# A change to a kernel

A Trainium2 kernel in Tile. Each change is traced through the code before it is run; then its result is given, and at the end why.

## The inputs

From the reference program:

~~~python
D_MODEL = 2048
BATCH = 1
SEQ = 256
DEPTH = 1
EPS = 1e-6
SSD_WIDTH = D_MODEL // 2
SSD_HEAD_DIM = 64
SSD_HEADS = SSD_WIDTH // SSD_HEAD_DIM
SSD_GROUPS = 2
SSD_STATE = 128
SSD_CONV = 4
SSD_CHUNK = 128
ATT_WIDTH = D_MODEL - SSD_WIDTH
ATT_HEAD_DIM = 128
ATT_HEADS = ATT_WIDTH // ATT_HEAD_DIM
ATT_KV_HEADS = 4
IDX_HEADS = 16
IDX_HEAD_DIM = 64
IDX_TOPK_MAX = 256
Q_BLOCK = 128
D_FF = 4 * D_MODEL
MIX_WIDTH = SSD_WIDTH + ATT_WIDTH
DT_COL_SCALE = 0.1
N_Z = SSD_WIDTH
N_BC = SSD_GROUPS * SSD_STATE
CONV_CH = SSD_WIDTH + 2 * N_BC
N_DT = SSD_HEADS
N_Q = ATT_HEADS * ATT_HEAD_DIM
N_KV = ATT_KV_HEADS * ATT_HEAD_DIM
N_QI = IDX_HEADS * IDX_HEAD_DIM
N_KI = IDX_HEAD_DIM
N_WI = IDX_HEADS
IN_SIZES = (N_Z, CONV_CH, N_DT, N_Q, N_KV, N_KV, N_QI, N_KI, N_WI)
IN_WIDTH = N_Z + CONV_CH + N_DT + N_Q + 2 * N_KV + N_QI + N_KI + N_WI
kernel_name = "hymba_ssd_dsa_hybrid"
_drawn_inputs = setup_inputs
def setup_inputs(seed: int = 0) -> dict:
    key = jax.random.key(seed)
    ks = jax.random.split(key, 20)
    f32 = jnp.float32
    nrm = lambda k, shape, s: jax.random.normal(k, shape, f32) * s
    gain = lambda k, shape: 1.0 + 0.02 * jax.random.normal(k, shape, f32)
    x = jax.random.normal(ks[0], (BATCH, SEQ, D_MODEL), f32)
    col_scale = jnp.ones((IN_WIDTH,), f32).at[N_Z + CONV_CH:N_Z + CONV_CH + N_DT].set(DT_COL_SCALE)
    w_in = nrm(ks[1], (DEPTH, D_MODEL, IN_WIDTH), D_MODEL ** -0.5) * col_scale
    conv_w = nrm(ks[2], (DEPTH, SSD_CONV, CONV_CH), SSD_CONV ** -0.5)
    conv_b = nrm(ks[3], (DEPTH, CONV_CH), 0.01)
    u = jax.random.uniform(ks[4], (DEPTH, SSD_HEADS), f32)
    dt0 = jnp.exp(u * (jnp.log(0.1) - jnp.log(0.001)) + jnp.log(0.001))
    dt_bias = dt0 + jnp.log(-jnp.expm1(-dt0))
    a_log = jnp.log(jax.random.uniform(ks[5], (DEPTH, SSD_HEADS), f32, 1.0, 16.0))
    d_skip = 1.0 + 0.1 * jax.random.normal(ks[6], (DEPTH, SSD_HEADS), f32)
    return {
        "x": x,
        "g_mix": gain(ks[7], (DEPTH, D_MODEL)),
        "w_in": w_in,
        "conv_w": conv_w,
        "conv_b": conv_b,
        "dt_bias": dt_bias,
        "a_log": a_log,
        "d_skip": d_skip,
        "g_ssd": gain(ks[8], (DEPTH, SSD_WIDTH)),
        "g_q": gain(ks[9], (DEPTH, ATT_HEAD_DIM)),
        "g_k": gain(ks[10], (DEPTH, ATT_HEAD_DIM)),
        "g_kidx": gain(ks[11], (DEPTH, IDX_HEAD_DIM)),
        "w_out": nrm(ks[12], (DEPTH, MIX_WIDTH, D_MODEL), MIX_WIDTH ** -0.5),
        "g_mlp": gain(ks[13], (DEPTH, D_MODEL)),
        "w_up": nrm(ks[14], (DEPTH, D_MODEL, D_FF), D_MODEL ** -0.5),
        "w_down": nrm(ks[15], (DEPTH, D_FF, D_MODEL), D_FF ** -0.5),
    }
def setup_inputs(seed=0):
    import zlib
    import numpy as np
    out = dict(_drawn_inputs(seed))
    spreads = {}
    factors = {'conv_b': 7.509, 'g_ssd': 4.752, 'g_q': 8.0, 'g_k': 8.0, 'g_kidx': 4.74, 'g_mlp': 3.415}
    for name, (base, spread) in spreads.items():
        noise = np.random.default_rng([zlib.crc32(name.encode()), seed]).standard_normal(out[name].shape)
        drawn = base * np.exp(spread * noise) if base else spread * noise
        out[name] = __import__('jax').numpy.asarray(drawn.astype(out[name].dtype))
    for name, factor in factors.items():
        out[name] = (out[name] * factor).astype(out[name].dtype)
    return out
~~~

## The kernel

This version passes the check below. Parts that the changes do not touch are left out, as marked.

~~~python
from contextlib import ExitStack, nullcontext
import numpy as np
import concourse.bass as bass
import concourse.tile as tile
from concourse import mybir
from concourse._compat import with_exitstack
F32 = mybir.dt.float32
F32R = mybir.dt.float32r
I32 = mybir.dt.int32
AF = mybir.ActivationFunctionType
OP = mybir.AluOpType
AX = mybir.AxisListType
P = 128
D = 2048
T = 256
NB = T // P
KT = D // P
DFF = 8192
EPS = 1e-6
NEG = -3.0e38
TAKEN = -3.4e38
MASKED = -1.0e30
TOPK = 64
HP = 600
WARM = 9
WB = 6
RB = 5
WIDE_R = 3
SPARE = 64
SHIFT = 16
SHIFT_W = 32
RUN = 4
STEP = 16
CUTS = {0: 320, 5: 144, 8: 160, 13: 160, 16: 160}
FIRST_W = 32
PARTS = (0, 11, 22, 32)
STEPS = (("SPSPSSPSSPP", "PSSPSPSSPSP"), ("SPSPSSPSSPP", "PSSPSPSSPSP"), ("SPSSPSPSPP", "PSSPSPSSPP"))
TAGS = (("mid", "acc"), ("acc", "mid"), ("mid", "acc"))
UP = ("acc", "mid", "acc")
RING = 16
LATE_DVE = 0.2
FITS = 0.1
MARGIN = 1.0
A11, A21, A12, A22 = range(4)
S1, S2, S4 = 4, 5, 6
S3 = 1
P1, M6, E, F = range(4)
Z0, XBC0, DT0, Q0, K0, V0, QI0, KI0, WI0, END = (
    0, 1024, 2560, 2576, 3600, 4112, 4624, 5648, 5712, 5728)
M0W = 304
IN_BLOCKS = [
    ("k", [(K0, V0)]),
    ("m0", [(KI0, END), (DT0, Q0), (V0, V0 + 208)]),
    ("qi", [(QI0, KI0)]),
    ("xbc", [(XBC0, DT0)]),
    ("m1", [(V0 + 208, QI0)]),
    ("q0", [(Q0, Q0 + 512)]),
    ("q1", [(Q0 + 512, K0)]),
    ("z0", [(Z0, Z0 + 512)]),
    ("z1", [(Z0 + 512, XBC0)]),
]
PAIRED = ("qi", "xbc")
VC = {}
_at = 0
for _n, _w in (("g_mix", 16), ("conv_w", 48), ("conv_b", 12), ("g_ssd", 8), ("g_mlp", 16), ("g_q", 1), ("g_k", 1), ("g_ki", 1)):
    VC[_n] = _at
    _at += _w
NVC = _at
VR = {}
_at = 0
for _n, _w in (("dt_bias", 16), ("a_log", 16), ("d_skip", 16)):
    VR[_n] = _at
    _at += _w
NVR = _at
@with_exitstack
def hymba_kernel(ctx: ExitStack, tc: tile.TileContext, x_first, xn, xt, w_in, w_out, w_up, w_down, vrow, out):
    nc = tc.nc
    ctx.enter_context(tc.manual_schedule(engines={nc.tensor.engine}))
    keep = ctx.enter_context(tc.tile_pool(name="keep", bufs=1))
    small = ctx.enter_context(tc.tile_pool(name="small", bufs=2))
    ps = ctx.enter_context(tc.tile_pool(name="ps", bufs=4, space=bass.MemoryType.PSUM))
    mid_stack = ExitStack()
    consts = mid_stack.enter_context(tc.tile_pool(name="consts", bufs=1))
    wts = mid_stack.enter_context(tc.tile_pool(name="wts", bufs=1))
    mid = mid_stack.enter_context(tc.tile_pool(name="mid", bufs=1))
    u4 = dict(tag="u4", bufs=6)
    u2 = dict(tag="u2", bufs=6)
    Y = dict(k=20, q=8, cb=11, pv=3, gate0=10, gate1=7, res=3, rr=16, conv=9, sc=2, dec=3, y=3)
    tasks = []
    done = set()
    def advance(t):
        try:
            t[1] = next(t[0])
        except StopIteration:
            tasks.remove(t)
            done.add(t[2])
    def spawn(task, name):
        tasks.append([task, 0, name])
        advance(tasks[-1])
    def step():
        for t in list(tasks):
            if isinstance(t[1], int) and t[1] > 0:
                t[1] -= 1
            elif not isinstance(t[1], str) or t[1] in done:
                advance(t)
    def need(name):
        while name not in done:
            step()
    def vcp(name, i=0):
        return vc[:, VC[name] + i:VC[name] + i + 1]
    def operands(src, n, load=None, shift=0, parts=2):
        pitch = (n + 63) // 64 * 64
        with tc.high_priority(offset=HP):
            raw = wts.tile([P, parts, pitch], F32, name="raw", tag="raw", bufs=RB)
            both = wts.tile([P, 2 * parts * pitch + SPARE], F32R, name="w2", tag="w2", bufs=WB)
            hi, lo = (both[:, shift + i * parts * pitch:shift + (i + 1) * parts * pitch]
                      .rearrange("p (k c) -> p k c", k=parts)[:, :, :n] for i in range(2))
            src = src.rearrange("p (k c) -> p k c", k=parts)
            step = parts if load is None else 1
            for i in range(0, parts, step):
                s = slice(i, i + step)
                nc.sync.dma_start(raw[:, s, :n], src[:, s])
                if load is not None:
                    load()
                nc.scalar.copy(hi[:, s], raw[:, s, :n])
                nc.vector.tensor_tensor(lo[:, s], raw[:, s, :n], hi[:, s].bitcast(F32), op=OP.subtract)
        return hi, lo
    other = []
    def interrupted(kind):
        yes = any(o != kind for o in other)
        other.clear()
        return yes
    def mp(name):
        other.append(name)
        return ps.tile([P, 512], F32, name=name, tag="mid")
    def accumulator(tag="acc"):
        return ps.tile([P, 512], F32, name="acc", tag=tag)
    def walk(a):
        return a.rearrange("p (c k i) -> p k c i", k=STEP // RUN, i=RUN)
    def product(src, n, left, load=None):
        acc = [accumulator(), accumulator()]
        cut = interrupted("product") and n == 512
        for kt in range(KT):
            if kt % 2 == 0:
                hi, lo = operands(src[kt // 2], n, load, SHIFT)
            wh, wl = hi[:, kt % 2], lo[:, kt % 2]
            ah, al = left(kt)
            for b in range(NB):
                s = slice(b * P, (b + 1) * P)
                three(acc[b][:, :n], ah[:, s], al[:, s], wh, wl, kt == 0, kt == KT - 1,
                      320 if cut and kt == b == 0 else None)
            step()
        other.append("product")
        return acc
    def three(out, ah, al, wh, wl, first, last, cut=None):
        go = walk if out.shape[-1] != 256 else (lambda a: a)
        at = [0, cut, out.shape[-1]] if cut else [0, out.shape[-1]]
        for i, j in zip(at, at[1:]):
            nc.tensor.matmul(go(out[:, i:j]), ah, go(wh[:, i:j]), start=first and i == 0, stop=False,
                             skip_group_check=True)
        nc.tensor.matmul(go(out), al, go(wh), start=False, stop=False, skip_group_check=True)
        nc.tensor.matmul(go(out), ah, go(wl), start=False, stop=last, skip_group_check=True)
    def product_t(src, right):
        acc = accumulator().rearrange("p (c t) -> p c t", c=2)
        for i in range(4):
            hi, lo = operands(src[i], 1024, shift=SHIFT, parts=1)
            c = i % 2
            for k in range(8):
                kt = 8 * (i // 2) + k
                x = right(kt)
                s = slice(k * P, (k + 1) * P)
                todo = [(hi, 0, 0, T), (lo, 0, 0, T), (hi, 0, T, T)]
                if interrupted("narrow"):
                    todo[:1] = [(hi, 0, 0, P), (hi, P, P, T - P)]
                for j, (w, at, fr, n) in enumerate(todo):
                    nc.tensor.matmul(acc[:, c, at:at + n], w[:, 0, s], x[:, fr:fr + n], start=(i + k + j == 0),
                                     stop=(i >= 2 and k == 7 and j == len(todo) - 1), skip_group_check=True)
                if k % 4 == 3:
                    step()
        other.append("narrow")
        return acc
    def product_w(src, right):
        acc = [accumulator(), accumulator()]
        n = 8
        for at in range(0, KT, n):
            for c, out in enumerate(acc):
                hi, lo = operands(src[c][:, at * P:(at + n) * P], P, shift=SHIFT_W, parts=n)
                for k in range(n):
                    x = right(at + k)
                    todo = [(hi, 0, 2 * T), (lo, 0, T)]
                    if interrupted("wide"):
                        todo[:1] = [(hi, 0, FIRST_W), (hi, FIRST_W, 2 * T - FIRST_W)]
                    for j, (w, fr, m) in enumerate(todo):
                        nc.tensor.matmul(walk(out[:, fr:fr + m]), w[:, k], walk(x[:, fr:fr + m]),
                                         start=(at + k + j == 0), stop=(at + k == KT - 1 and j == len(todo) - 1),
                                         skip_group_check=True)
                    if k % 4 == 3:
                        step()
        other.append("wide")
        return acc
    ones = consts.tile([P, P], F32, name="ones")
    nc.gpsimd.memset(ones, 1.0)
    warm = small.tile([P, 1], F32, name="warm")
    nc.scalar.activation(warm, ones[:, :1], AF.Exp)
    pt = ps.tile([P, 512], F32, name="ps_w", tag="mid")
    for i in range(WARM):
        nc.tensor.matmul(pt[:, :P], ones, ones, start=True, stop=True)
    xv = keep.tile([P, T + NVC], F32, name="xv")
    vc = xv[:, T:]
    keep.tile([P, 48], F32, name="gap0")
    hx = keep.tile([P, KT, 2 * T], F32R, name="hx")
    keep.tile([P, 16], F32, name="gap1")
    room = keep.tile([P, 4096], F32, name="room", tag="xr")
    x_done = []
    n_done = []
    ss1 = keep.tile([P, NB, 4], F32, name="ss1")
    halves = [slice(0, 256), slice(256, 512)]
    def load_x(kt):
        if kt == 0:
            nc.sync.dma_start(xv, x_first)
            x_done.append(xv)
        elif kt == 1:
            x_done.append(mid.tile([P, 2, T], F32, name="xT", **u4)[:, 0])
            nc.sync.dma_start(x_done[1], xt[:, 1, :])
        else:
            both = mid.tile([P, 2, T], F32, name="xT", **u4)
            nc.sync.dma_start(both, xt[:, kt:kt + 2, :])
            x_done.extend(both[:, i] for i in range(2))
    def cast_x(kt, first):
        xT = x_done[kt][:, :T]
        if kt == 0:
            hi, raw = first
            nc.vector.tensor_scalar(hx[:, kt, :T], xT, vcp("g_mix", kt), None, op0=OP.mult)
            nc.scalar.copy(hi[:, 0, halves[0]], raw[:, 0, halves[0]])
            nc.vector.tensor_copy(hi[:, 0, halves[1]], raw[:, 0, halves[1]])
        else:
            nc.scalar.activation(hx[:, kt, :T], xT, AF.Copy, scale=vcp("g_mix", kt))
        nc.vector.scalar_tensor_tensor(hx[:, kt, T:], xT, vcp("g_mix", kt), hx[:, kt, :T].bitcast(F32),
                                       op0=OP.mult, op1=OP.subtract)
    def load_n(j):
        n_done.append(mid.tile([P, NB, 512], F32, name="xrow", **u4))
        nc.sync.dma_start(n_done[j], xn[:, :, 512 * j:512 * j + 512])
    def square_n(j):
        for b in range(NB):
            nc.scalar.activation(n_done[j][:, b, :], n_done[j][:, b, :], AF.Square, accum_out=ss1[:, b, j:j + 1])
    def h_left(kt):
        return hx[:, kt, :T], hx[:, kt, T:]
# ... lines 248 to 253 left out
    def in_block(name, load=None):
        o, n = in_off[name]
        src = w_in[o:o + n * D].rearrange("(g p c) -> g p c", g=8, p=P)
        return product(src, n, h_left, load)
    def first_blocks():
# ... lines 259 to 261 left out
        for kt in range(KT):
            if kt % 2 == 0:
                with tc.high_priority(offset=HP):
                    tiles = []
                    for src, n in zip(srcs, (512, M0W)):
                        pitch = (n + 63) // 64 * 64
                        raw = wts.tile([P, 2, pitch], F32, name="raw", tag="raw", bufs=RB)
                        both = wts.tile([P, 4 * pitch + SPARE], F32R, name="w2", tag="w2", bufs=WB)
# ... lines 270 to 310 left out
    def in_pair(name, i):
        o = in_off[name][0] + i * 256 * D
        return product_t(w_in[o:o + 256 * D].rearrange("(h p c) -> h p c", h=4, p=P), lambda kt: hx[:, kt, :])
    first_of_all = tc.high_priority()
    first_of_all.__enter__()
    jp = consts.tile([P, P], I32, name="jp")
    nc.gpsimd.iota(jp, pattern=[[1, P]], base=0, channel_multiplier=-1)
    ident = consts.tile([P, P], F32, name="ident")
    nc.vector.tensor_scalar(ident, jp, 0.0, None, op0=OP.is_equal)
    le = consts.tile([P, P], F32, name="le")
    nc.vector.tensor_scalar(le, jp, 0.0, None, op0=OP.is_ge)
    gt = consts.tile([P, P], F32, name="gt")
    nc.vector.tensor_scalar(gt, jp, 0.0, None, op0=OP.is_lt)
    gtr = consts.tile([P, P], F32R, name="gtr")
    nc.vector.tensor_copy(gtr, gt)
    neg = consts.tile([P, T], F32, name="neg")
# ... lines 327 to 329 left out
    def rsqrt(dst, src, scale, name, v=nc.vector):
        shape = list(src.shape)
        h = small.tile(shape, F32, name=f"rx_{name}", tag="rx")
        v.tensor_scalar(h, src, 0.5 * scale, 0.5 * EPS, op0=OP.mult, op1=OP.add)
        y = small.tile(shape, I32, name=f"ry_{name}", tag="ry")
        v.tensor_scalar(y, h.bitcast(I32), -0.5, float(0x5F3759DF - (1 << 22) - (1 << 31)), op0=OP.mult, op1=OP.add)
        yf = y.bitcast(F32)
        t = small.tile(shape, F32, name=f"rt_{name}", tag="rt")
# ... lines 338 to 342 left out
    rstd = keep.tile([P, NB], F32, name="rstd")
    rrow = mid.tile([P, T], F32, name="rrow")
    vr = keep.tile([P, 48], F32, name="vr")
    def stats():
        nc.sync.dma_start(vr, vrow)
        sst1 = small.tile([P, NB], F32, name="sst1", tag="sst1")
# ... lines 349 to 351 left out
        dg = mid.tile([P, NB, P], F32, name="dg", **u2)
# ... lines 353 to 359 left out
    def evac(dst, src, b):
        nc.scalar.activation(dst, src, AF.Copy, scale=rstd[:, b:b + 1])
# ... lines 362 to 364 left out
    def transposes(src, n, name):
        pt = mp(f"pt_{name}")
        for i in range(n):
            nc.tensor.transpose(pt[:, i * P:(i + 1) * P], src[:, i * P:(i + 1) * P], ident)
        return pt
    def head_norm(acc, dst, gain, name):
        if name[0] != "k":
            yield "rstd"
        s4 = small.tile([P, NB, 4], F32, name="s4", tag="s4")
        r4 = small.tile([P, NB, 4], F32, name="r4", tag="r4")
        src = []
        for b in range(NB):
            t = mid.tile([P, 512], F32, name="qn", **u2)
# ... lines 378 to 382 left out
            sq = mid.tile([P, 512], F32, name="sq", **u2)
# ... lines 384 to 400 left out
    sm = [mid.tile([P, 96], F32, name=f"sm{b}") for b in range(NB)]
    kss = keep.tile([P, NB], F32, name="kss")
    krs = keep.tile([P, NB], F32, name="krs")
    kih = mid.tile([P, T], F32R, name="kih")
    kil = mid.tile([P, 2, T], F32R, name="kil")
    qis = []
    wis = mid.tile([P, NB, 16], F32, name="wis")
    def index_keys():
        for b in range(NB):
            j = small.tile([P, 64], F32, name="kj", tag="kj")
# ... lines 411 to 413 left out
        for b in range(NB):
            kd.append(mid.tile([P, 2, 64], F32, name=f"kd{b}", **u2))
# ... lines 416 to 428 left out
    def index_queries(acc):
        st = mid.tile([P, 4, T], F32R, name="qis", **u4)
        qis.append(st)
        s4 = st.rearrange("p (c r) t -> p c r t", r=2)
        for i in range(2):
            s, o = slice(64 * i, 64 * i + 64), slice(64 - 64 * i, 128 - 64 * i)
            nc.scalar.copy(s4[s, :, i, :], acc[s])
            nc.vector.tensor_tensor(s4[o, :, i, :], acc[s], s4[s, :, i, :].bitcast(F32), op=OP.subtract)
    def row(n, w=16):
        return vr[:, VR[n]:VR[n] + w]
    dt = mid.tile([P, NB, 16], F32, name="dt")
    adt = mid.tile([P, NB, 16], F32, name="adt")
    adh = mid.tile([P, NB, 16], F32R, name="adh")
    adl = mid.tile([P, NB, 16], F32R, name="adl")
    dst_ = mid.tile([P, 16], F32, name="dstate")
    eac = mid.tile([P, 16], F32, name="eac")
    def rates():
        ea = mid.tile([P, 16], F32, name="ea")
        nc.scalar.activation(ea, row("a_log"), AF.Exp)
        e = mid.tile([P, NB, 16], F32, name="sp_e")
        for b in range(NB):
            nc.vector.tensor_tensor(dt[:, b, :], sm[b][:, 80:96], row("dt_bias"), op=OP.add)
        na = mid.tile([P, NB, 16], F32, name="sp_a")
        nc.vector.scalar_tensor_tensor(na, dt, -1.0, dt, op0=OP.mult, op1=OP.max)
        nc.scalar.activation(e, na, AF.Exp, scale=-1.0)
        s = mid.tile([P, NB, 16], F32, name="sp_s")
# ... lines 455 to 457 left out
        u = mid.tile([P, NB, 16], F32, name="sp_u")
        nc.vector.tensor_tensor(u, s, s, op=OP.mult)
        pl = mid.tile([P, NB, 16], F32, name="sp_p")
# ... lines 461 to 476 left out
    amask = mid.tile([P, NB, T], F32, name="amask")
    def choose(b):
        nk = (b + 1) * P
        sc = mid.tile([P, T], F32, name=f"sc{b}", tag="sc", bufs=2)
        first = True
        for g in range(4):
# ... lines 483 to 487 left out
            for r in range(2):
                rl = mid.tile([P, 2, T], F32, name="rl", **u2)
# ... lines 490 to 498 left out
        for it in range(TOPK // 8):
            m8 = small.tile([P, 8], F32, name="m8", tag="m8")
# ... lines 501 to 505 left out
    def index():
        yield "index_keys"
        yield 5
        yield from choose(0)
        yield from choose(1)
    xs = mid.tile([P, NB, 1024], F32, name="xs")
    bc = mid.tile([P, 4, T], F32, name="bc")
    hd = lambda t: t.rearrange("p (h d) -> p h d", d=64)
    def conv(acc, i):
        pad = mid.tile([P, 2, T + 3], F32, name="pad", tag="pad", bufs=2)
        nc.gpsimd.memset(pad[:, :, :3], 0.0)
        nc.vector.tensor_tensor(pad[:, :, 3:], acc, rrow[:, None, :].to_broadcast([P, 2, T]), op=OP.mult)
        o = mid.tile([P, 2, T], F32, name="xc", **u2) if i < 4 else bc[:, 2 * (i - 4):2 * (i - 4) + 2, :]
# ... lines 519 to 536 left out
    bn = mid.tile([P, T], F32, name="bn")
    cbm = mid.tile([P, NB, 2, P], F32, name="cbm")
    def inputs():
        yield "conv3"
        xdd[0] = mid.tile([P, 1024], F32, name="xdd", **u4)
        nc.vector.tensor_tensor(hd(xdd[0]), hd(xdt[:, 0, :]), dst_[:, :, None].to_broadcast([P, 16, 64]), op=OP.mult)
    def states():
# ... lines 544 to 558 left out
        state = mid.tile([P, 1024], F32, name="state", **u4)
# ... lines 560 to 565 left out
    def ssd(c, g):
        m = []
        for q in range(2):
            h0 = 8 * g + 4 * q
            vvs = []
            for a in (adh, adl):
                vvs.append(mid.tile([P, 4, P], F32R, name="vv", tag="vv", bufs=4))
# ... lines 573 to 578 left out
            mt = mid.tile([P, 4, P], F32, name="mt", **u2)
# ... lines 580 to 590 left out
        if c == 1:
            pt = mp("ps_yo")
            nc.tensor.matmul(pt, bc[:, 2 + g, P:], xdd[1][:, 512 * g:512 * g + 512], start=True, stop=True)
            t = mid.tile([P, 512], F32, name="yo", **u2)
# ... lines 595 to 597 left out
    def ssd_all():
        yield "states"
        yield 2
        for g in range(2):
            for c in range(NB):
                yield from ssd(c, g)
            done.add(f"ssd{g}")
    yah = mid.tile([P, 8, T], F32R, name="yah")
    yal = mid.tile([P, 8, T], F32R, name="yal")
    def split(hi, lo, k0, b, pt):
        p3 = pt.rearrange("p (k t) -> p k t", k=4)
        s = slice(b * P, (b + 1) * P)
        nc.scalar.copy(hi[:, k0:k0 + 4, s], p3)
        nc.vector.tensor_tensor(lo[:, k0:k0 + 4, s], p3, hi[:, k0:k0 + 4, s].bitcast(F32), op=OP.subtract)
    def attend(hp, b, qT):
        nk = (b + 1) * P
        L = mid.tile([P, 4, T], F32, name=f"L{b}", **u4)
        mx = small.tile([P, 4], F32, name="mx", tag="mx")
        sm4 = small.tile([P, 4], F32, name="sm4", tag="sm4")
# ... lines 617 to 632 left out
        for kb in range(b + 1):
            t = mid.tile([P, 512], F32, name=f"pT{b}{kb}", **u2)
# ... lines 635 to 647 left out
    def attention(hp, acc):
        q = [mid.tile([P, 4, P], F32, name=f"qT{hp}{b}", tag="qT", bufs=3) for b in range(NB)]
        yield from head_norm(acc, q, vcp("g_q"), f"q{hp}")
        yield "k"
        yield "index"
        yield 2
        for b in (1, 0):
            spawn(attend(hp, b, q[b]), f"att{hp}{b}")
            yield 3
# ... lines 657 to 671 left out
    def gate(g, acc):
        s2 = small.tile([P, NB], F32, name="s2", tag="s2")
        r2 = small.tile([P, NB], F32, name="r2", tag="r2")
        zs = []
        for b in range(NB):
            zs.append(mid.tile([P, 512], F32, name="zs", **u2))
# ... lines 678 to 680 left out
        for b in range(NB):
            nc.vector.tensor_tensor(rows[b], rows[b], zs[b], op=OP.mult)
            j = mid.tile([P, 512], F32, name="zj", **u2)
            nc.scalar.activation(j, rows[b], AF.Square, accum_out=s2[:, b:b + 1])
        rsqrt(r2, s2, 1.0 / 512, f"z{g}", nc.vector)
        hi = mid.tile([P, 4, T], F32R, name="ysh", **u4)
        lo = mid.tile([P, 4, T], F32R, name="ysl", **u4)
# ... lines 688 to 694 left out
    def run():
# ... lines 696 to 733 left out
        xr = keep.tile([P, NB, D], F32, name="xr", tag="xr")
        for j in range(4):
            nc.sync.dma_start(xr[:, :, 512 * j:512 * j + 512], xn[:, :, 512 * j:512 * j + 512])
        def y_left(kt):
            if kt < 8:
                return yah[:, kt, :], yal[:, kt, :]
            need(f"gate{kt // 4 - 2}")
            hi, lo = ys[kt // 4 - 2]
            return hi[:, kt % 4, :], lo[:, kt % 4, :]
        ss2 = keep.tile([P, NB, 4], F32, name="ss2")
        box = []
        def squares(j, rows, junk):
            for b in range(NB):
                nc.scalar.activation(junk[b], rows[b], AF.Square, accum_out=ss2[:, b, j:j + 1])
        def residual(j, acc):
# ... lines 749 to 754 left out
            if not box:
                box.append(keep.tile([P, KT, 2 * T], F32R, name="x2x", tag="hx"))
            yield from split_rows(rows, box[0][:, :, :T], box[0][:, :, T:], 4 * j, lambda kt: vcp("g_mlp", kt),
                                  urgent)
            if j < 3:
                squares(j, rows, [mid.tile([P, 512], F32, name="junk2", **u2) for _ in range(NB)])
# ... lines 761 to 764 left out
    def x2(kt):
        if kt >= KT - 4:
            need("res3")
        return box[0][:, kt, :]
# ... lines 769 to 771 left out
    sst = keep.tile([P, NB], F32, name="sst")
    rs2 = keep.tile([P, NB], F32, name="rs2")
    factors = keep.tile([P, 2 * NB], F32, name="rs4")
    rs4, mean2 = (factors[:, i * NB:(i + 1) * NB] for i in range(2))
    def row_factors(junk):
        squares(3, [xr[:, b, 1536:] for b in range(NB)], junk)
        nc.vector.tensor_reduce(out=sst, in_=ss2, axis=AX.X, op=OP.add)
        rsqrt(rs2, sst, 1.0 / D, "x2")
        nc.vector.tensor_tensor(rs4, rs2, rs2, op=OP.mult)
        nc.vector.tensor_scalar(mean2, sst, 1.0 / D, EPS, op0=OP.mult, op1=OP.add)
    mid_stack.close()
    units = ctx.enter_context(tc.tile_pool(name="units", bufs=1))
    mlp = ctx.enter_context(tc.tile_pool(name="mlp", bufs=1))
    carry = units.tile([P, 8, 512], F32, name="carry")
    ring = mlp.tile([P, 2 * RING * 512 + SPARE], F32R, name="w2m")
    half = [slice(0, 512), slice(512, 1024)]
    order = {}
    for h in range(3):
        own = [[i for i, s in enumerate(STEPS[h][0]) if s == c] for c in "SP"]
        for j in range(2):
            left = [list(o) for o in own]
            order[h, j] = [(left["SP".index(s)].pop(0), s == "S") for s in STEPS[h][j]]
    PE, ACT, DVE, DMA = range(4)
    RATES = {ACT: (0.833e-3, 0.08), DVE: (1.04e-3, 0.075)}
    ops = []
    class Op:
        def __init__(self, engine, size, emit, *after):
            self.engine, self.emit, self.start = engine, emit, None
            self.time = size if engine in (PE, DMA) else RATES[engine][0] * size + RATES[engine][1]
            self.after = [a for a in after + (last.get(engine),) if a]
            if engine in last:
                last[engine] = self
            self.due = 1e9
            self.number = len(ops)
            ops.append(self)
        def seen(self, engine):
            return self.start + self.time + (LATE[self.engine] if engine != self.engine or engine in (ACT, DVE) else 0)
    LATE = {PE: 0.2, ACT: 0.17, DVE: LATE_DVE, DMA: 2.0}
    last = {PE: None, DMA: None}
    urgent = lambda: tc.high_priority(offset=HP)
    banks = {tag: [[[] for _ in range(4)], 0, None] for tag in ("acc", "mid")}
    def bank(tag):
        slots, at, before = banks[tag]
        banks[tag][1] = (at + 1) % 4
        return slots[at], list(slots[at]) + [before]
# ... lines 817 to 820 left out
    def load(src, n):
        box = []
        def emit():
            with urgent():
                box.append(mlp.tile([P, 2048 // n, n], F32, name="rawm", bufs=WIDE_R))
                nc.sync.dma_start(box[0], src.rearrange("p (k c) -> p k c", c=n))
        raws.append([])
        return box, Op(DMA, 2.8, emit, *raws[-1 - WIDE_R])
    def pieces(hi, lo, x, n, *after):
        def first():
            with urgent():
                nc.scalar.copy(hi(), x())
        def second():
            with urgent():
                nc.vector.tensor_tensor(lo(), x(), hi().bitcast(F32), op=OP.subtract)
        a = Op(ACT, n, first, *after)
        d = Op(DVE, n, second, a)
        raws[-1] += [a, d]
        return a, d
    def take(n):
        nonlocal head, wide
        if wide:
            wide, head = False, head + 1
        at = [(head + i) % RING for i in range(n)]
        head = (head + n) % RING
        return at
# ... lines 847 to 852 left out
                runs.append([i, q, 1])
        made = {}
        for i, q, n in runs:
            hi, lo = (ring[:, a:a + 512 * n].rearrange("p (k c) -> p k c", k=n)
                      for a in (SHIFT + 512 * q, SHIFT + 512 * (RING + q)))
            both = pieces(lambda hi=hi: hi, lambda lo=lo: lo, lambda i=i, n=n: x()[:, i:i + n], 512 * n, *after,
                          *[r for k in range(n) for r in reader[q + k]])
            for k in range(n):
                made[q + k] = both
                reader[q + k] = []
        return [((ring[:, SHIFT + 512 * q:SHIFT + 512 * q + 512],
                  ring[:, SHIFT + 512 * (RING + q):SHIFT + 512 * (RING + q) + 512]), q, made[q]) for q in at]
    def up_weights(src):
        nonlocal head, wide
        raw, got = load(src, P)
        q = head if head + 4 <= RING else 0
        wide, head = True, (q + 4) % RING
        hi, lo = (ring[:, at:at + 2048].rearrange("p (k c) -> p k c", c=P)
                  for at in (SHIFT_W + 512 * q, SHIFT_W + 512 * (RING + q)))
        done = pieces(lambda: hi, lambda: lo, lambda: raw[0], 2048, got,
                      *[r for i in range(q, q + 5) for r in reader[i % RING]])
        for i in range(q, q + 4):
            reader[i] = []
        return hi, lo, q, done
    def plain(src):
        raw, got = load(src, 512)
        w22, w11, w21, w12 = split(take(4), lambda: raw[0], got)
        return [[w11, w12], [w21, w22]]
    def seven(src):
        raw, got = load(src, 512)
        own = split(take(3), lambda: raw[0][:, :3], got)
        low = [w[2][1] for w in own]
        def add(out, a, b):
            def emit():
                with urgent():
                    nc.vector.tensor_tensor(out(raw[0]), a(raw[0]), b(raw[0]), op=OP.add)
            return emit
        two = Op(DVE, 1024, add(lambda r: r[:, ::3], lambda r: r[:, :2], lambda r: r[:, 3:].to_broadcast([P, 2, 512])),
                 *low)
        outer = split(take(2), lambda: raw[0][:, ::3], two)
        for i in range(1, 3):
            two = Op(DVE, 512, add(lambda r, i=i: r[:, i], lambda r, i=i: r[:, i], lambda r, i=i: r[:, i - 1]), two)
        inner = split(take(2), lambda: raw[0][:, 1:3], two)
        raws[-1].append(two)
        return own[1], own[2], own[0], outer[1], outer[0], inner[0], inner[1]
    u = {}
    ready = {}
    acc_of = {}
    ps_of = {}
    homes = {}
    kept_p = {}
    factors_done = None
    full = [None]
    r_free = []
    def place(j, i):
        b, c = divmod(i, 2)
        return xr[:, b, 1024 * j + 512 * c:1024 * j + 512 * c + 512]
    def fresh(tag, box):
        slot, after = bank(tag)
        def alloc():
            box.append(accumulator(tag))
        return slot, after, alloc
    def seed_acc(h, j, i):
        tag = TAGS[h][j]
        box = []
        slot, after, alloc = fresh(tag, box)
        key = (h, j)
        acc_of.setdefault(key, []).append([box, slot, None, tag, after, alloc])
        me = acc_of[key][-1]
        if key == (2, 1):
            return
        def emit():
            alloc()
            if h:
                nc.scalar.copy(box[0], place(j, i))
            else:
                nc.scalar.activation(box[0], place(j, i), AF.Copy, scale=mean2[:, i // 2:i // 2 + 1])
        me[2] = Op(ACT, 512, emit, *after, homes.get((j, i)), factors_done)
        banks[tag][2] = me[2]
        slot[:] = [me[2]]
        me[5] = None
    def seed_p(h, j, i):
        tag = TAGS[h][1 - j]
        box = []
        slot, after, alloc = fresh(tag, box)
        ps_of.setdefault((h, j), []).append([box, slot, None, tag, after, alloc])
        me = ps_of[h, j][-1]
        if not h:
            return
        def emit():
            alloc()
            nc.scalar.copy(box[0], carry[:, 4 * j + (P1, F, E, M6)[i]])
        me[2] = Op(ACT, 512, emit, *after, kept_p[j, i])
        banks[tag][2] = me[2]
        slot[:] = [me[2]]
        me[5] = None
    def up_unit(h, g):
        nonlocal factors_done
        tag = "mid" if (h, g) in ((0, 1), (0, 3)) else UP[h]
        marked = STEPS[h][0][g] == "S"
        final = g == len(STEPS[h][0]) - 1
        sums = []
        f = []
        for c in range(2):
            if h + g == 0:
                acc, done = [first[c]], Op(PE, KT * 0.333, lambda: None)
                slot = banks["acc"][0][c]
                banks["acc"][1] = 2
            else:
                hi, lo, q, made = up_weights(w_up[PARTS[h] + g][c])
                acc = []
                slot, after, alloc = fresh(tag, acc)
                for k in range(0, KT, 4):
                    def emit(k=k, acc=acc, alloc=alloc, hi=hi, lo=lo, c=c):
                        if k == 0:
                            if h == 0 and g == 1 and c == 0:
                                other.append("again")
                            alloc()
                        for i in range(k, k + 4):
                            x = x2(i)
                            todo = [(hi, 0, 2 * T), (lo, 0, T)]
                            if interrupted("wide"):
                                todo[:1] = [(hi, 0, FIRST_W), (hi, FIRST_W, 2 * T - FIRST_W)]
                            for n, (a, fr, m) in enumerate(todo):
                                nc.tensor.matmul(walk(acc[0][:, fr:fr + m]), a[:, i], walk(x[:, fr:fr + m]),
                                                 start=(i + n == 0), stop=(i == KT - 1 and n == len(todo) - 1),
                                                 skip_group_check=True)
                            other.append("wide")
                    done = Op(PE, 4 * 0.333, emit, *made, *(after if k == 0 else ()))
                    if k == 0:
                        banks[tag][2] = done
                    reader[q + k // 4] = [done]
            if final and c and h + g:
                for i in range(2):
                    seed_p(h, 0, i)
            def copy(c=c, acc=acc):
                if c == 0:
                    f.append(mlp.tile([P, 7, P], F32, name="r"))
                r = f[0][:, :4].rearrange("p (c b) t -> p c (b t)", c=2)
                nc.scalar.copy(r[:, c], acc[0][:, T:])
            def plus(c=c, acc=acc):
                r = f[0][:, :4].rearrange("p (c b) t -> p c (b t)", c=2)
                nc.vector.tensor_tensor(r[:, c], r[:, c], acc[0][:, :T], op=OP.add)
            a = Op(ACT, T, copy, done, *(r_free if c == 0 else sums))
            sums.append(Op(DVE, T, plus, a))
            slot[:] = [a, sums[-1]]
        if final:
            for i in range(2, 4):
                seed_p(h, 0, i)
        def square():
            r = f[0][:, :4].rearrange("p (c b) t -> p c (b t)", c=2)
            nc.vector.scalar_tensor_tensor(r, r, 0.0, r, op0=OP.max, op1=OP.mult)
        d = Op(DVE, 512, square, *sums)
        if marked:
            for n, out, a, b, op in ((P, S3, A11, A21, OP.subtract), (P, S2, A22, S3, OP.add)):
                d = Op(DVE, n, lambda out=out, a=a, b=b, op=op: nc.vector.tensor_tensor(
                    f[0][:, out], f[0][:, a], f[0][:, b], op=op), d)
            d = Op(DVE, 2 * P, lambda: nc.vector.tensor_tensor(
                f[0][:, S1::2], f[0][:, A11:A22:2], f[0][:, S2, None].to_broadcast([P, 2, P]), op=OP.subtract), d)
        if (h, g) == (0, 3):
            factors_done = Op(DVE, 2500, lambda: row_factors([carry[:, b] for b in range(NB)]))
        n = 7 if marked else 4
        at = STEPS[h][0][:g].count(STEPS[h][0][g])
        at = at if n == 7 else 10 - at
        box = u[h, g] = []
        def high():
            box.append(units.tile([P, n, P], F32R, name="uh", tag=f"uh{at}", bufs=1))
            box.append(units.tile([P, n, P], F32R, name="ul", tag=f"ul{at}", bufs=1))
            nc.scalar.copy(box[0], f[0][:, :n])
        a = Op(ACT, n * P, high, d)
        d = Op(DVE, n * P, lambda: nc.vector.tensor_tensor(box[1], f[0][:, :n], box[0].bitcast(F32), op=OP.subtract), a)
        ready[h, g] = [a, d]
        r_free[:] = [a, d]
    cut = {}
    count = [0]
    def go(out, left, slot, w, first, last=False):
        three(out, left[0][:, slot], left[1][:, slot], *w, first, last, cut.get(count[0]))
        count[0] += 1
    def add(b, j, c, src, store=False):
        c = slice(1024 * j + c.start, 1024 * j + c.stop)
        nc.vector.scalar_tensor_tensor(xr[:, b, c], src, rs4[:, b:b + 1], xr[:, b, c], op0=OP.mult, op1=OP.add)
        if store:
            nc.sync.dma_start(out[b * P:(b + 1) * P, c], xr[:, b, c])
    def product(bank_of, x, slot, w, start, stop, after, begin):
        box, where, set_, tag, free, alloc = bank_of
        def emit():
            if begin:
                cut.clear()
                if interrupted("down"):
                    cut.update(CUTS)
                count[0] = 0
            if bank_of[5]:
                bank_of[5]()
                bank_of[5] = None
            go(box[0], x, slot, w[0], start, stop)
            if stop:
                other.append("down")
        new = alloc and not bank_of[2]
        me = Op(PE, 0.66, emit, *w[2], *after, bank_of[2], *(free if new else ()))
        if new:
            banks[tag][2] = me
        bank_of[2] = me
        return me
    def down_half(h, j):
        steps = order[h, j]
        end = (h, j) == (2, 1)
        marks = [t for t, s in enumerate(steps) if s[1]]
        opened = set() if end else set(range(4))
        kept = []
        done = []
        for t, (g, marked) in enumerate(steps):
            src = w_down[j, PARTS[h] + g]
            w = seven(src) if marked else plain(src)
            x = u[h, g]
            after = ready[h, g]
            final = t == len(steps) - 1
            if marked:
                b11, b21, b22, t1, t3, t2, t4 = w
                new = t == marks[0] and not h
                acc, ps7 = acc_of[h, j], ps_of[h, j]
                for n, (to, slot, right) in enumerate(((acc[0], A12, b21), (acc[1], S4, b22), (acc[2], A22, t4),
                                                       (ps7[0], A11, b11), (ps7[1], S1, t1), (ps7[2], S3, t3),
                                                       (ps7[3], S2, t2))):
                    p = product(to, x, slot, right, new if n > 2 else n not in opened, t == marks[-1] and n > 2, after,
                                t == 0 and n == 0)
                    opened.add(n)
                    reader[right[1]] = [p]
                    if t == marks[-1] and n > 2:
                        i = n - 3
                        k = Op(ACT, 512, lambda i=i, to=to: nc.scalar.copy(carry[:, 4 * j + (P1, F, E, M6)[i]], to[0][0]), p,
                               to[2])
                        kept_p[j, i] = k
                        to[1][:] = [k]
                        done.append(k)
                if t == marks[-1] and j == 0:
                    for i in range(4):
                        seed_acc(h, 1, i)
                if t == marks[-1] and h == 2:
                    m = carry[:, 4 * j:4 * j + 4]
                    for size, out, a, b, op in (
                            (512, m[:, M6], m[:, P1], m[:, M6], OP.subtract), (512, m[:, E], m[:, M6], m[:, E], OP.add),
                            (1024, m[:, M6::2], m[:, F, None].to_broadcast([P, 2, 512]), m[:, M6:F], OP.subtract)):
                        done = [Op(DVE, size, lambda out=out, a=a, b=b, op=op: nc.vector.tensor_tensor(out, a, b, op=op),
                                   *done)]
            elif end and t >= len(steps) - 2:
                kept.append((x, w, after))
            else:
                acc = acc_of[h, j]
                turn = [(2 * b + c, k) for k in range(2) for c in range(2) for b in range(NB)]
                for n, (i, k) in enumerate(sorted(turn) if final else turn):
                    b, c = divmod(i, 2)
                    p = product(acc[i], x, 2 * k + b, w[k][c], i not in opened, final and k == 1, after, t == 0 and n == 0)
                    opened.add(i)
                    if b:
                        reader[w[k][c][1]] = [p]
                    if final and k:
                        def save(i=i):
                            if h + j == 2:
                                nc.scalar.activation(place(j, i), acc[i][0][0], AF.Copy, scale=rs4[:, i // 2:i // 2 + 1])
                            else:
                                nc.scalar.copy(place(j, i), acc[i][0][0])
                        homes[j, i] = Op(ACT, 512, save, p)
                        acc[i][1][:] = [homes[j, i]]
                if final and j == 0:
                    for i in range(4):
                        seed_p(h, 1, i)
        if h < 2:
            return
        for b, i in ((0, P1), (1, E)):
            done.append(Op(DVE, 1024, lambda b=b, i=i: add(b, j, slice(0, 1024), carry[:, 4 * j + i:4 * j + i + 2]
                                                           .rearrange("p k c -> p (k c)"), not j),
                           *done, *[homes[j, 2 * b + c] for c in range(2)]))
        if not j:
            return
        def rest(to, i, c, n, tail):
            b = i // 2
            size = c.stop - c.start
            def emit():
                first = n
                for left, w, _ in kept:
                    for k in range(2):
                        go(to() if size == 512 else to()[:, c], left, 2 * k + b, [x[:, c] for x in w[k][i % 2][0]], first,
                           tail and left is kept[-1][0] and k == 1)
                        first = False
            return Op(PE, 4 * (0.66 if size == 512 else 0.34), emit, *[o for _, w, a in kept for k in range(2)
                                                                     for o in w[k][i % 2][2] + tuple(a)], acc_of[h, j][i][2])
        acc = acc_of[h, j]
        for i in (0, 2, 1):
            p = rest(lambda i=i: acc[i][0][0], i, slice(0, 512), False, True)
            Op(DVE, 512, lambda i=i: add(i // 2, 1, half[i % 2], acc[i][0][0], True), p, *done)
        c0, c1 = slice(0, 256), slice(256, 512)
        p = rest(lambda: acc[3][0][0], 3, c0, False, True)
        a = Op(DVE, 256, lambda: add(1, 1, slice(512, 768), acc[3][0][0][:, c0], True), p, *done)
        a = Op(DVE, 256, lambda: add(1, 1, slice(768, 1024), acc[3][0][0][:, c1]), p, a)
        more = []
        def last_bank():
            more.append(accumulator(TAGS[2][0]))
            return more[0]
        p = rest(lambda: more[0] if more else last_bank(), 3, c1, True, True)
        Op(DVE, 256, lambda: add(1, 1, slice(768, 1024), more[0][:, c1], True), p, a)
    for h in range(3):
        for g in range(PARTS[h + 1] - PARTS[h]):
            up_unit(h, g)
            if g == 5:
                for i in range(4):
                    seed_acc(h, 0, i)
        for j in range(2):
            down_half(h, j)
    users = [[] for _ in ops]
    for o in ops:
        for a in o.after:
            users[a.number].append(o)
    now = 0.0
    for o in ops:
        if o.engine == PE:
            o.due = now
            now += o.time
    def each():
        waiting = [len(o.after) for o in ops]
        for o in ops:
            if not waiting[o.number]:
                yield o
        pending = [o for o in ops if not waiting[o.number]]
        while pending:
            for n in users[pending.pop().number]:
                waiting[n.number] -= 1
                if not waiting[n.number]:
                    pending.append(n)
                    yield n
    for o in reversed(list(each())):
        if o.engine != PE:
            o.due = min([o.due] + [n.due - o.time - LATE[o.engine] for n in users[o.number]])
    waiting = [len(o.after) for o in ops]
    free = {e: 0.0 if e == PE else -10.0 for e in range(4)}
    able = {e: [o for o in ops if o.engine == e and not o.after] for e in range(4)}
    behind = 0.0
    plan = []
    while any(able.values()):
        best = None
        for e, some in able.items():
            at = {o.number: max([free[e]] + [a.seen(e) for a in o.after]) for o in some}
            if not some:
                continue
            o = min(some, key=lambda o: (o.due, o.number))
            soon = min(some, key=lambda o: (at[o.number], o.due))
            end = at[soon.number] + soon.time
            if end < max(at[o.number] + FITS, o.due + behind - MARGIN):
                if at[soon.number] < at[o.number]:
                    o = soon
            if best is None or at[o.number] < best[0]:
                best = at[o.number], o
        o = best[1]
        o.start = best[0]
        free[o.engine] = o.start + o.time
        if o.engine == PE:
            behind = max(behind, o.start - o.due)
        able[o.engine].remove(o)
        plan.append(o)
        for n in users[o.number]:
            waiting[n.number] -= 1
            if not waiting[n.number]:
                able[n.engine].append(n)
    if len(plan) < len(ops):
        raise Exception("order")
    with tc.manual_schedule(engines={nc.scalar.engine, nc.vector.engine}):
        for o in plan:
            o.emit()
def _tiles(w, n):
    m = w.shape[1] // n
    g = w.shape[0] // 256
    return np.ascontiguousarray(w.reshape(g, 2, P, m, n).transpose(3, 0, 2, 1, 4)).reshape(m, g, P, 2 * n)
def _pairs(w):
    m = w.shape[1] // 256
    return np.ascontiguousarray(w.reshape(2, 8, P, m, 2, P).transpose(3, 0, 4, 2, 1, 5)).reshape(m, 4, P, 1024)
def _columns(w):
    m = w.shape[1] // 256
    return np.ascontiguousarray(w.reshape(KT, P, m, 2, P).transpose(2, 3, 1, 0, 4)).reshape(m, 2, P, KT * P)
def _quarters(w):
    w = w.reshape(32, 2, P, 2, 2, 512)
    w = np.stack([w[:, k, :, :, c] for k, c in ((1, 1), (0, 0), (1, 0), (0, 1))], axis=3)
    return np.ascontiguousarray(w.transpose(2, 0, 1, 3, 4)).reshape(2, 32, P, 4 * 512)
def kernel(x, g_mix, w_in, conv_w, conv_b, dt_bias, a_log, d_skip, g_ssd, g_q, g_k, g_kidx, w_out, g_mlp,
           w_up, w_down):
    import concourse.bacc as bacc
    from concourse.bass_utils import run_bass_kernel_spmd as run
    a = {k: np.asarray(v) for k, v in locals().items() if k in _NAMES}
# ... lines 1239 to 1261 left out
    args = {k: nc.dram_tensor(f"in_{k}", v.shape, F32, kind="ExternalInput").ap() for k, v in arrays.items()}
    out = nc.dram_tensor("out_y", (T, D), F32, kind="ExternalOutput").ap()
# ... lines 1264 to 1267 left out
_NAMES = ("x", "g_mix", "w_in", "conv_w", "conv_b", "dt_bias", "a_log", "d_skip", "g_ssd", "g_q", "g_k", "g_kidx",
          "w_out", "g_mlp", "w_up", "w_down")
~~~

## The check

Each version is built for the chip and then run in the instruction-level simulator with its race detector on. The run must end, and the outputs must be finite and agree with the reference within bounds. A version can fail by a data race, a semaphore race, a deadlock, NaN or inf, wrong values, a read of memory that it has not written, or a refusal by the build. The simulator fills memory that was never written with NaN and refuses most reads of bytes that still belong to an earlier tile. Tile gives a tile its slot at its first write; tiles of one tag take their slots in the order in which the code first writes them, while other ready work may be reordered; a deadlock over slots is found when the kernel is built.

## Change 1, to the kernel above

~~~diff
--- before.py
+++ after.py
@@ -34,13 +34,13 @@
 CUTS = {0: 320, 5: 144, 8: 160, 13: 160, 16: 160}
 FIRST_W = 32
 PARTS = (0, 11, 22, 32)
-STEPS = (("SPSPSSPSSPP", "PSSPSPSSPSP"), ("SPSPSSPSSPP", "PSSPSPSSPSP"), ("SPSSPSPSPP", "PSSPSPSSPP"))
+STEPS = (("SSPSPSPSSPP", "PSSPSPSSPSP"), ("SSPSPSPSSPP", "PSPSSPSPSSP"), ("SPSSPSPSPP", "SSPSPSSPPP"))
 TAGS = (("mid", "acc"), ("acc", "mid"), ("mid", "acc"))
 UP = ("acc", "mid", "acc")
 RING = 16
 LATE_DVE = 0.2
 FITS = 0.1
-MARGIN = 1.0
+MARGIN = 4.0
 A11, A21, A12, A22 = range(4)
 S1, S2, S4 = 4, 5, 6
 S3 = 1
@@ -1010,7 +1010,7 @@
             d = Op(DVE, 2 * P, lambda: nc.vector.tensor_tensor(
                 f[0][:, S1::2], f[0][:, A11:A22:2], f[0][:, S2, None].to_broadcast([P, 2, P]), op=OP.subtract), d)
         if (h, g) == (0, 3):
-            factors_done = Op(DVE, 2500, lambda: row_factors([carry[:, b] for b in range(NB)]))
+            factors_done = Op(DVE, 2500, lambda: row_factors([carry[:, b] for b in range(NB)]), d)
         n = 7 if marked else 4
         at = STEPS[h][0][:g].count(STEPS[h][0][g])
         at = at if n == 7 else 10 - at
@@ -1075,7 +1075,8 @@
                                                        (ps7[3], S2, t2))):
                     p = product(to, x, slot, right, new if n > 2 else n not in opened, t == marks[-1] and n > 2, after,
                                 t == 0 and n == 0)
-                    opened.add(n)
+                    if n < 3:
+                        opened.add(n)
                     reader[right[1]] = [p]
                     if t == marks[-1] and n > 2:
                         i = n - 3
~~~

### Trace

1. The diff, in order.
 - `STEPS`: new strings for (0,0), (1,0), (1,1) and (2,1). They drive `order`, the `uh{at}`/`ul{at}` tags, the ring slots, `marks`, and the first writers of the PSUM banks.
 - `MARGIN` 1.0 to 4.0: only the choice rule of the plan.
 - `factors_done` gains the dependency `d`; it touches `carry[:, 0:2]`, `ss2`, `mean2` and `rs4`.
 - `opened.add(n)` becomes conditional on `n < 3`: start flags of the four `acc` banks of (2,1).

2. Does every string still fit its partner?
 - "SSPSPSPSSPP" has S at 0,1,3,5,7,8 (six) and five P. "PSSPSPSSPSP" and "PSPSSPSPSSP" have six and five.
 - For h=2, "SPSSPSPSPP" and "SSPSPSSPPP" have five and five.
 - `left[...].pop(0)` therefore never runs dry, and each g keeps its S or P kind in both halves.
 - Tags: S takes at=0..5 with n=7, P takes 10 down to 6 with n=4. No two live units share one and the shapes stay constant.

3. Can `high` of (1,g) replace a unit still to be read? Its chain is `d`, `sums`, `copy`, then a PE op. PE ops are chained through `last[PE]`, so that PE op follows every product of down_half(0,1). Closed.

4. Do the ends of the strings suit the code? Every half ends in P, so `final and k` saves `homes`. For (2,1), t=8 and t=9 go to `kept`, which must hold plain weights; both are P. `marks[-1]` is 6. The kept weights use 4+4 of 16 ring slots and nothing is taken afterwards.

5. (2,1) now begins with S, where `opened` is empty.
 - t=0: n=0,1,2 are `acc[0..2]`, each with `n not in opened` true, so start=True. n=3..6 are `ps7`, with `new` False because h=2; these were seeded by `seed_p` from `carry`.
 - t=1: 0..2 are open, so they accumulate.
 - t=2 (P): turn order i=0,2,1,3. `acc[3]` is not in `opened`, so start=True, then it is added.
 - With the old line, n=3 (a `ps7` product) would have marked 3 as open and `acc[3]` would have begun without a start. The condition prevents that.
 - For other halves `opened` is already {0,1,2,3}, so nothing changes.

6. Cuts: at t=0 count 0 splits 320/192 on `acc[0]`. Only the first piece has start. The Trainium skill says start clears the written bits of the whole bank and a later matmul overwrites where a bit is clear, so the second piece is right. Counts 5, 8, 13 and 16 fall on banks already begun or seeded, but for count 5 in (0,0), which begins `ps7[2]` with start on its first piece only; 144/368 and 160/352 are multiples of 16.

7. Are (2,1)'s banks free?
 - `acc` has tag "acc". Those slots were set to the `kept_p` copies of (2,0) just before `seed_acc(2,1)`. Allocation is `acc[0..2]`, then `acc[3]`; no other "acc" tile comes between.
 - `ps` has tag "mid" and its seeds wait for `homes[0,i]`, saved after (2,0)'s last P step. They hang on earlier PE work, so there is no cycle. `last_bank` follows `kept_p` at t=6.

8. Seeded banks need set bits, since ScalarE writes do not set them. (0,0)'s `acc` uses "mid". Units (0,1) and (0,3), with two tiles each, fill four banks over 512 columns, and those lines are unchanged. ps(0,0) at t=0 still has `new` True, because `marks[0]` is 0.

9. Could the added `d` close a cycle or leave `carry` overwritten late? `d` hangs on unit (0,3)'s sums only. `factors_done` feeds the seeds after g=5, which precede the first down product. `kept_p` writes `carry` after those products, so the junk squares come first. `mean2` is read only by seeds that list `factors_done`.

10. Ring: the wide weights spill 16 columns into slot q+4, or for q=12 into lo slot 0.
 - After the last unit, `take` skips that slot. SS takes q+5..q+18, that is up to q+2 on the next lap; t=2 takes q+3..q+6.
 - If a wrap splits that run, the part with q+4 also holds q+5 and q+6, whose readers are t=0 products, later on PE than the wide reads. The spill is safe.

11. `MARGIN` 4.0 lowers `o.due + behind - MARGIN`, so fewer jumps ahead. The plan still takes only ops whose `after` is met. Bodies of `residual`, `split_rows`, `run` and part of `split` (the `runs` lines) are left out.

12. Forecast: no fault is found. The riskiest new access is the first product into `acc[3]` of (2,1), closed by `if n < 3:`, which leaves it to be opened with start at t=2. A pass is expected, the remaining doubt being schedule effects in unseen code.

Verdict before the run: it passes the check (chance of passing: 88 in 100).

### Result

The version passed the check. It also gave the right result on a Trainium2 chip.

## Why change 1 passed

A near version read memory that it had not written, or went out of bounds:

~~~text
RuntimeError: Attempt to read data for psum tensor acc_8698 (id: 223) accessed memory that's potentially conflicting with
  - acc_8314 (line 137, id: 215)
~~~

From that version to this one:

~~~diff
--- before.py
+++ after.py
@@ -1076,5 +1076,6 @@
                     p = product(to, x, slot, right, new if n > 2 else n not in opened, t == marks[-1] and n > 2, after,
                                 t == 0 and n == 0)
-                    opened.add(n)
+                    if n < 3:
+                        opened.add(n)
                     reader[right[1]] = [p]
                     if t == marks[-1] and n > 2:
~~~

The riskiest access is the first write of `acc[3]` in half (2,1), where `opened` starts empty and nothing seeds its `acc` banks. The string "SSPSPSSPPP" begins that half with two marked steps. Each writes `acc[0]` to `acc[2]` as n = 0 to 2 and the four `ps7` banks as n = 3 to 6; `acc[3]` is first written at t=2.

With `if n < 3:` the set holds {0, 1, 2} at t=2, so `i not in opened` gives `acc[3]` its start. The near version's bare `opened.add(n)` also put 3 there, for a `ps7` product, so `acc[3]` began with start=False. The Trainium skill states the deciding rule: such a matmul accumulates wherever an earlier matmul left the written bit set. That reads the bank's former tile, which is the message's "Attempt to read data for psum tensor acc_8698" against `acc_8314`. The message does not say which tiles these are; likely `acc[3]` of (2,1) and the last `ps7` bank of (2,0), which shares tag "acc".

The kernel before the change had the bare line too, but its (2,1) string began with P, whose turn opens all four banks with start.

The trace in hindsight. The forecast was right. Step 5 decided it: it found that `acc[3]` waits until t=2 and that the old line would have marked 3 as open, which the near run bears out.

Step 4 is false where it says "Every half ends in P, so `final and k` saves `homes`": in (2,1) the last two steps go to `kept`, so that branch is not reached and the later adds use `homes[1, ...]` saved in (1,1). The slip is harmless.

Step 6 is false for (2,1) where it says "at t=0 count 0 splits 320/192 on `acc[0]`". The products of (2,0), which come just before on PE, append only "down" to `other`, so `interrupted("down")` is false, `cut` stays empty and no product of (2,1) is split. That slip is harmless too.

Step 10 rests on the left-out `runs` lines and starting `head`; step 11 on left-out bodies. The passing run settles both for the simulator, and the correct chip result agrees.

To carry over. When the order of steps that first write unseeded PSUM banks changes, run by hand each index added to the set that decides start, and check that an index used for a different group of banks cannot mark a bank as begun.
